# A change to a kernel

A Trainium2 kernel in Tile. Each change is traced through the code before it is run; then its result is given, and at the end why.

## The inputs

From the reference program:

~~~python
D_MODEL = 2048
BATCH = 1
SEQ = 512
DEPTH = 1
MEM_LEN = 256
EPS = 1e-6
NEG = -1e30
BIG = 1e30
NSA_HEADS = 8
NSA_KV_HEADS = 2
NSA_GROUP = NSA_HEADS // NSA_KV_HEADS
NSA_DK = 128
NSA_DV = 128
CMP_LEN = 32
CMP_STRIDE = 16
CMP_HIDDEN = 256
SEL_BLOCK = 64
SEL_TOP = 16
WINDOW = 512
NSA_QBLOCK = 64
GLA_HEADS = 4
GLA_DK = 128
GLA_DV = 256
GLA_GATE_RANK = 16
GLA_GATE_NORM = 16.0
GLA_CHUNK = 64
D_MIX = NSA_HEADS * NSA_DV + GLA_HEADS * GLA_DV
MEM_HEADS = 4
MEM_DH = 128
D_FF = -(-8 * D_MODEL // (3 * 256)) * 256
IN_SIZES = (
    NSA_HEADS * NSA_DK,
    NSA_KV_HEADS * NSA_DK, NSA_KV_HEADS * NSA_DV,
    NSA_KV_HEADS * NSA_DK, NSA_KV_HEADS * NSA_DV,
    NSA_KV_HEADS * NSA_DK, NSA_KV_HEADS * NSA_DV,
    3 * NSA_HEADS,
    GLA_HEADS * GLA_DK, GLA_HEADS * GLA_DK,
    GLA_HEADS * GLA_DV,
    GLA_GATE_RANK,
    GLA_HEADS * GLA_DV,
)
D_IN = sum(IN_SIZES)
kernel_name = 'hymba_nsa_gla_alibi_memory_block'
~~~

The reference program's inputs, by name, type and shape:

~~~text
x: float32 [1, 512, 2048]
mem: float32 [1, 256, 2048]
g_mix: float32 [1, 2048]
w_in: float32 [1, 2048, 5672]
b_nsa_gate: float32 [1, 24]
g_q: float32 [1, 128]
g_kc: float32 [1, 128]
g_ks: float32 [1, 128]
g_kw: float32 [1, 128]
pe_k: float32 [1, 32, 128]
pe_v: float32 [1, 32, 128]
w_ck1: float32 [1, 4096, 256]
w_ck2: float32 [1, 256, 128]
w_cv1: float32 [1, 4096, 256]
w_cv2: float32 [1, 256, 128]
g_nsa_out: float32 [1, 128]
w_gk2: float32 [1, 16, 512]
b_gk: float32 [1, 512]
g_gla_out: float32 [1, 256]
w_out: float32 [1, 2048, 2048]
g_cross: float32 [1, 2048]
g_mem: float32 [1, 2048]
w_cq: float32 [1, 2048, 512]
w_ck: float32 [1, 2048, 512]
w_cv: float32 [1, 2048, 512]
g_cq: float32 [1, 128]
g_ck: float32 [1, 128]
w_co: float32 [1, 512, 2048]
g_ffn: float32 [1, 2048]
w_gu: float32 [1, 2048, 11264]
w_down: float32 [1, 5632, 2048]
~~~

## The kernel

This version passes the check below. Parts that the changes do not touch are left out, as marked.

~~~python
import math
from contextlib import ExitStack
import numpy as np
import concourse.bass as bass
import concourse.tile as tile
from concourse import mybir
from concourse._compat import with_exitstack
F32 = mybir.dt.float32
F32R = mybir.dt.float32r
U32 = mybir.dt.uint32
AF = mybir.ActivationFunctionType
OP = mybir.AluOpType
AX = mybir.AxisListType
T = 512
D = 2048
KT = D // 128
MEM = 256
NT = T // 128
D_FF = 5632
NF = D_FF // 128
KP = KT // 2
NB = D_FF // 512
AHEAD = 150
EVICT = 170
NK = NF // 2
NH = 8
GH = 4
GATE_NORM = 16.0
EPS = 1e-6
HEAD_SCALE = 128.0 ** -0.5
LEVELS = (64, 32, 16, 8, 4, 2, 1)
UM = {s: 128 + 64 * n for n, s in enumerate(LEVELS)}
POFF = (0, 128, 384, 768)
PTB = 1
MIX_ORDER = (0, 1, 4, 5, 2, 3, 8, 9, 10, 11, 12, 6, 13, 14, 15, 7)
IN_ORDER = (1, 2, 8, 3, 9, 4, 10, 5, 11, 6, 12, 7, 13)
TOFF = (0, 512, 896, 1152)
W_SUM, W_NORM, W_LEVEL = 3, 2, 2
FIRST_SUM, LAST_SUM = 70, 576
X_AT = ("KV", (3, 12, 14, 7, 15, 13, 2, 1, 0, 8)), ("KS", (11, 4, 5, 6)), ("q1", (9,)), ("on", (10,))
OC = "M", "M", "on", "KV"
SV = {}
# ... lines 43 to 48 left out
NSV = _n
@with_exitstack
def hybrid_block(ctx: ExitStack, tc: tile.TileContext, x_t, mem_t, sv, cmat, umask, w_a, w_r67, w_v, w_vg, w_v3,
                 w_vsw, w_gk2, w_c1, w_c2, w_out, w_cq, w_ck, w_cv, w_co, w_gu, w_down, y_t):
    nc = tc.nc
    V, S, G, PE = nc.vector, nc.scalar, nc.gpsimd, nc.tensor
    const = ctx.enter_context(tc.tile_pool(name="const", bufs=1))
    held = ExitStack()
    pool_b = held.enter_context(tc.tile_pool(name="sbb", bufs=1))
    first = ExitStack()
    pool = first.enter_context(tc.tile_pool(name="sba", bufs=1, side="right"))
    LATE = {"X", "P", "PH", "PL", "Q", "n", "e", "st", "ss", "sm", "mn", "cf"}
    dram = ctx.enter_context(tc.tile_pool(name="dram", bufs=8, space=bass.MemoryType.DRAM))
    psp = ctx.enter_context(tc.tile_pool(name="ps", bufs=1, space=bass.MemoryType.PSUM))
    def sb(shape, tag, bufs, dt=F32):
        return (pool_b if tag in LATE else pool).tile(shape, dt, name=tag, tag=tag, bufs=bufs)
    def small(tag, bufs):
        return sb([128, 32], tag, bufs)
    def triple(tag):
        return small(tag, 2)[:, :3 * NT].rearrange("p (a i) -> p a i", i=NT)
    for tag, n, bufs in (("wh", 1024, 3), ("wl", 1024, 3), ("w", 1024, 4), ("KS", 544, 4)):
        sb([128, n], tag, bufs, F32R if tag in ("wh", "wl") else F32)
    ones_r = pool.tile([128, 128], F32R, name="ones_r")
    for tag, bufs in (("KV", 12), ("on", 3), ("q1", 2), ("rs", 1)):
        sb([128, 512], tag, bufs)
    cm = pool.tile([128, 640], F32, name="cm")
    vc = pool.tile([96, 256], F32R, name="vc")
# ... lines 76 to 78 left out
    def bank(tag):
        return psp.tile([128, 512], F32, name=tag, tag=tag, bufs={"mm": 3, "s": 2, "t": 2, "o": 1}[tag])
    BUFS = {"X": 32, "KV": 12, "M": 4, "Q": 4, "st": 6, "e": 2, "q1": 2, "n": 3, "on": 3, "rs": 1, "ss": 1}
    def row(tag, dt=F32):
        return sb([128, 512], tag, BUFS[tag], dt)
    last_mm = [None]
    def mm(*args, **kw):
        last_mm[0] = PE.matmul(*args, **kw)
    class Flows:
        def __init__(self):
            self.now, self.live, self.marks = 0, [], []
        def start(self, gen):
            f = [0, gen]
            self.live.append(f)
            self.step(f)
        def step(self, f):
            try:
                f[0] = self.now + next(f[1])
            except StopIteration:
                self.live.remove(f)
        def tick(self):
            self.now += 1
            while self.marks and self.marks[0][0] <= self.now:
                self.marks.pop(0)[1]()
            for f in list(self.live):
                if f[0] <= self.now:
                    self.step(f)
        def until(self, ready):
            while not ready():
                self.tick()
        def drain(self):
            self.until(lambda: not self.live)
    flows = Flows()
    td = [dram.tile([128, 2048], F32, name="td", tag="td", bufs=NK) for kp in range(NK)]
    def add_quarters(j, accumulate):
        dst = [td[i % NK][:, 1024 * (i // NK):1024 * (i // NK) + 1024] for i in (j, j - NK)]
        def go():
            if accumulate:
                i = G.dma_start(dst[0], dst[1] if j >= NK else w_down[1, j], accum_op=OP.add, max_dma_last_dim=2048)
            else:
                i = G.dma_start(dst[0], w_down[0 if j >= NK else 3, j % NK])
            tc.add_manual_dep(i.ins, last_mm[0].ins.name,
                              mybir.DependencyInfo(mybir.DependencyClass.Sync, mybir.DependencyReason.DATA),
                              reason="in its turn")
        return go
    gu0 = [dram.tile([128, 2048], F32, name="gu0", tag="gu0", bufs=KP) for kp in range(KP)]
    def add_block(kp, k):
        d = gu0[kp]
        def go():
            if k == 0:
                i = G.dma_start(d, w_gu[0, kp])
            else:
                dst, src = ((d[:, 512:1536], w_gu[0, kp, :, 1024:2048]), (d[:, 1536:2048], d[:, 512:1024]),
                            (d[:, 0:512], d[:, 1536:2048]))[k - 1]
                i = G.dma_start(dst, src, accum_op=OP.add, max_dma_last_dim=2048)
            tc.add_manual_dep(i.ins, last_mm[0].ins.name,
                              mybir.DependencyInfo(mybir.DependencyClass.Sync, mybir.DependencyReason.DATA),
                              reason="in its turn")
# ... lines 137 to 142 left out
    def split(hi, lo, src, gain=None):
        if gain is None:
            S.copy(hi, src)
            V.tensor_sub(lo, src, hi)
        else:
            S.activation(hi, src, AF.Copy, scale=gain)
            V.scalar_tensor_tensor(lo, src, gain, hi, op0=OP.mult, op1=OP.subtract)
    def split_row(src, gain=None, tag="X"):
        pair = row(tag, F32R), row(tag, F32R)
        split(*pair, src, gain)
        return pair
    class Weights:
        def __init__(self, src, cols, cut=1024, ahead=400, raws=(), step=1024):
            self.src, self.cols, self.cut, self.step, self.raws, self.parts = src, cols, cut, step, raws, []
            if ahead:
                with tc.high_priority(offset=ahead):
                    while len(self.parts) * cut < cols:
                        self.load()
        def load(self):
# ... lines 162 to 168 left out
            for b in range(0, n, self.step):
                c = slice(b, min(b + self.step, n))
                nc.sync.dma_start(raw[:, c], self.src[:, a + c.start:a + c.stop])
                split(hi[:, c], lo[:, c], raw[:, c])
            self.parts.append((hi, lo))
        def __call__(self, a, n):
            if a // self.cut == len(self.parts):
                self.load()
            hi, lo = self.parts[a // self.cut]
            c = a % self.cut
            return hi[:, c:c + n], lo[:, c:c + n]
    def mm3(ps, lhs, rhs, start, stop, again=False):
        mm(ps, lhs[0], rhs[0], start=start, stop=False, skip_group_check=again)
        mm(ps, lhs[0], rhs[1], start=False, stop=False, skip_group_check=again)
        mm(ps, lhs[1], rhs[0], start=False, stop=stop, skip_group_check=again)
    def part(pair, a, n):
        return pair[0][:, a:a + n], pair[1][:, a:a + n]
    held_vecs = const.tile([128, 192], F32, name="vecs")
    vecs = held_vecs[:, :NSV]
    ident = const.tile([128, 128], F32, name="ident")
    gates = pool.tile([128, NT, 24], F32, name="gates")
    fold = pool.tile([128, 64], F32, name="fold")
    nc.sync.dma_start(vecs, sv)
    S.preload_act_table_set("natural_log_exp_and_others")
    dist, cdist = cm[:, 0:512], cm[:, 512:640]
    def vec(name, i=0, p=slice(0, 128)):
        a = SV[name][0] + i
        return vecs[p, a:a + 1]
    eps, one = vec("eps"), vec("one")
    ones = pool.tile([128, 64], F32, name="ones")
# ... lines 199 to 205 left out
    def inv_rms(dst, src, n, tmp):
        S.activation(dst, src, AF.Ln, bias=eps, scale=1.0 / n)
        S.activation(dst, dst, AF.Exp, scale=-0.5)
        S.activation(tmp, dst, AF.Square)
        V.scalar_tensor_tensor(tmp, src, n * EPS, tmp, op0=OP.add, op1=OP.mult)
        V.tensor_scalar(tmp, tmp, -0.5 / n, 1.5, op0=OP.mult, op1=OP.add)
        V.tensor_mul(dst, dst, tmp)
    def column_sums(sq, cols=T, tag="n", ps="s", wait=1):
        hi, lo = row(tag, F32R)[:, :cols], row(tag, F32R)[:, :cols]
        split(hi, lo, sq)
        yield wait
        ps = bank(ps)[:, :cols]
        mm(ps, ones_r, hi, start=True, stop=False)
        mm(ps, ones_r, lo, start=False, stop=True)
        return ps
    def token_norm(ss, n, cols=T):
        rs = row("rs")[:, :cols]
        ps = yield from column_sums(ss, cols)
        inv_rms(rs, ps, n, row("n")[:, :cols])
        return rs
    def token_norm_col(ss, n, tiles, more=None):
        ps = bank("s")
        for i in range(tiles):
            mm(ps[:, i:i + 1], ss[:, 128 * i:128 * i + 128], one, start=True, stop=more is None)
            if more is not None:
                mm(ps[:, i:i + 1], more[:, 128 * i:128 * i + 128], one, start=False, stop=True)
        rc = const.tile([128, 8], F32, name="rc", tag="rc", bufs=4)[:, :tiles]
        inv_rms(rc, ps[:, :tiles], n, const.tile([128, 32], F32, name="rt", tag="rt", bufs=1)[:, :tiles])
        return rc
    def head_norm(ps, rs, gain, dst, cols=T):
# ... lines 236 to 250 left out
    def wide(dt=F32):
        return sb([128, 544], "KS", 4, dt)
    def project(w, src, cols=T, m=128):
        ps = bank("mm")
        for kt in range(len(src)):
            mm3(ps[:m, :cols], w(m * kt, m), src[kt], start=kt == 0, stop=kt == len(src) - 1)
            if kt % (2 * T // cols) == 1:
                flows.tick()
        return ps[:m, :cols]
    def natural(src, lhs, cols, n, before=None, after=None, tags=("mm", "mm", "o", "mm"), each=1):
        banks_ = [bank(tags[i]) for i in range(n // each)]
        acc = [banks_[i // each][:, cols * (i % each):cols * (i % each) + 512 // each] for i in range(n)]
        for kq in range(4):
# ... lines 264 to 266 left out
            for k in range(4):
                kt = 4 * kq + k
                for i in range(n):
                    mm3(acc[i][:, :cols], lhs(kt, i), w(cols * k, cols), start=kt == 0 and i % each == 0,
                        stop=kt == KT - 1 and i % each == each - 1)
                    if i % 2:
                        flows.tick()
# ... lines 274 to 276 left out
    def natural_end(acc, a, b, r, dst):
        out = []
        for i, t in enumerate(acc):
            d = dst(i)
            out.append(d)
            if isinstance(d, tuple):
                split(*d, t[:, a:b], r[:, i:i + 1])
            else:
                S.activation(d, t[:, a:b], AF.Copy, scale=r[:, i:i + 1])
        return out
    mg = []
    squares = []
    def load_mem(kt):
        t = row("st")
        nc.sync.dma_start(t, mem_t[:, MEM * kt:MEM * kt + 512])
        pair = row("X", F32R), row("X", F32R)
        for k in range(2):
            p = part(pair, MEM * k, MEM)
            split(*p, t[:, MEM * k:MEM * k + MEM], vec("g_mem", kt + k))
            mg.append(p)
        squares.append(t)
    def add_squares(ss):
        while squares:
            if ss is None:
                ss = row("ss")
                S.activation(ss, squares.pop(0), AF.Square)
            else:
                sq = row("n")
                S.activation(sq, squares.pop(0), AF.Square)
                V.tensor_add(ss, ss, sq)
        return ss
    mem = {"ss": None}
    def mem_before(kq):
        if kq == 3:
            while len(mg) < KT:
                load_mem(len(mg))
            mem["ss"] = add_squares(mem["ss"])
            flows.start(mem_norm())
    def mem_after(kq):
        with tc.high_priority(offset=-40):
            mem["ss"] = add_squares(mem["ss"])
    def mem_lhs(kt, i):
        if kt == len(mg):
            load_mem(kt)
        return part(mg[kt], 128 * i, 128)
    memkv = {}
    def keep(t, tag, bufs):
        d = dram.tile([128, 512], F32, name=tag, tag=tag, bufs=bufs)
        G.dma_start(d, t)
        return d
    def spill(t):
        d = dram.tile([128, 512], F32, name="spill")
        G.dma_start(d, t)
        return d
    def mem_norm():
        s = mem["ss"][:, :MEM]
        V.tensor_add(s, s, mem["ss"][:, MEM:])
        r = yield from token_norm(s, D, MEM)
        mem["rs"] = r[:, None, :].to_broadcast([128, 2, MEM])
        mem["col"] = token_norm_col(s, D, 2)
    def mem_values(acc):
        while "col" not in mem:
            yield 1
        for i, t in enumerate(natural_end(acc, 0, 512, mem["col"], lambda i: row("Q"))):
            memkv["v", i] = spill(t)
    def mem_keys(a, ps):
        while "rs" not in mem:
            yield 1
        ck = row("Q")
        yield from head_norm(ps, mem["rs"], vec("g_ck"), ck)
        memkv["k", a] = spill(ck)
    acc_v = [bank("mm"), bank("o")]
    acc_k = [bank("t"), bank("t")]
    for kq in range(4):
# ... lines 351 to 356 left out
        for k in range(4):
# ... lines 358 to 361 left out
            for h in range(4):
                mm3(acc_k[h // 2][:, MEM * (h % 2):MEM * (h % 2) + MEM], wk(512 * k + 128 * h, 128), mg[kt],
                    start=kt == 0 and h % 2 == 0, stop=kt == KT - 1 and h % 2 == 1)
            flows.tick()
        mem_after(kq)
    flows.start(mem_values(acc_v))
    for a in range(2):
        flows.start(mem_keys(a, acc_k[a]))
    nc.sync.dma_start(ident, cmat[:, 0:128])
    nc.sync.dma_start(cm, cmat[:, 128:768])
    xg = []
    ss = row("ss")
    def load_x(kt):
        xr = row("st")
        with tc.high_priority(offset=100):
            nc.sync.dma_start(xr, x_t[:, kt, :])
        xg.append(split_row(xr, vec("g_mix", kt)))
        if kt == 0:
            S.activation(ss, xr, AF.Square)
        else:
            sq = row("n")
            S.activation(sq, xr, AF.Square)
            V.tensor_add(ss, ss, sq)
    def x_ahead(kq):
        while len(xg) < min(4 * kq + 4, KT):
            load_x(len(xg))
        if kq == 3:
            flows.start(x_norm())
    def x_lhs(kt, i):
        return part(xg[kt], 128 * i, 128)
    norm = {}
    def x_norm():
        norm["row"] = yield from token_norm(ss, D)
        norm["col"] = token_norm_col(ss, D, NT)
# ... lines 396 to 404 left out
    for i in range(2):
        nc.sync.dma_start(um[i], umask[:, 512 * i:512 * i + 512])
    nc.sync.dma_start(gkr, w_gk2)
    def in_tile(n):
        return project(Weights(w_a[n], 2048), xg)
    def gate_logits(acc):
# ... lines 411 to 429 left out
        for i in range(NT):
            PE.transpose(pg[:96, 128 * i:128 * i + 128], al[:, i, :96], ident)
        S.copy(ga, pg[:96])
        V.tensor_sub(ga[32:64], pg[32:64], ga[32:64])
# ... lines 434 to 439 left out
    vl.append(v23)
    V.tensor_add(fold, ident[:, :64], ident[:, 64:])
    mix = [None] * KT
    glas = []
    def gla_head(h, qk):
        c, u = row("KV"), row("KV")
        while "ga" not in norm:
            yield 1
        pz = bank("s")
        mm(pz, gk2[:, 128 * h:128 * h + 128], ga, start=True, stop=True)
        b = vec("b_gk", h)
        t1 = row("n")
# ... lines 452 to 463 left out
        V.tensor_sub(u.rearrange("p (n s) -> p n s", s=64), e64[:, :, None].to_broadcast([128, 8, 64]), c8)
        while len(qk) < 2:
            yield 1
        q, k = qk
        at = sb([128, 1280], "P", 2)
        G.memset(at[:, :512], 0.0)
        diag = at[:, :512].rearrange("p (j i) -> p j i", i=128)
        def place(s, ps):
            if s == 0:
                m = um[0][:, 0:128][:, None, :].to_broadcast([128, NT, 128])
                V.copy_predicated(diag, m, ps.rearrange("p (j i) -> p j i", i=128))
                return
            c = UM[s]
            m = um[c // 512][:, c % 512:c % 512 + 64].rearrange("p (n s) -> p n s", s=s)
            k = 64 // s
            d = at[:, :512].rearrange("p (j n t s) -> p j n t s", j=NT, t=2, s=s)[:, :, :, 1]
            V.copy_predicated(d, m[:, None].to_broadcast([128, NT, k, s]),
                              ps[:, :256].rearrange("p (j n s) -> p j n s", j=NT, s=s))
        yield 1
        ps = bank("s")
        for j in range(NT):
            b = slice(128 * j, 128 * j + 128)
            mm(ps[:, b], k[:, b], q[:, b], start=True, stop=True)
        place(0, ps)
        def level(s, ex):
            def v(t):
                return t.rearrange("p (n t s) -> p n t s", t=2, s=s)
            V.tensor_mul(v(ex)[:, :, 0], v(k)[:, :, 0], v(ex)[:, :, 0])
            V.tensor_mul(v(ex)[:, :, 1], v(q)[:, :, 1], v(ex)[:, :, 1])
            return ex
        def prepare(s):
# ... lines 495 to 499 left out
            if s > 64:
# ... lines 501 to 508 left out
                if s == 128:
                    V.tensor_add(e128, ev[:, :, 0], ev[:, :, 1])
            elif s < 64:
                c3 = c.rearrange("p (n s) -> p n s", s=2 * s)
                V.tensor_sub(ex.rearrange("p (n s) -> p n s", s=2 * s), c3,
# ... lines 514 to 519 left out
        def products(s, qk):
            ps = bank("s")
            if s == 256:
                mm(ps[:, 0:256], qk[:, 0:128], qk[:, 256:512], start=True, stop=True)
                mm(ps[:, 256:512], qk[:, 128:256], qk[:, 256:512], start=True, stop=True)
                V.tensor_copy(at[:, 640:1152], ps)
            elif s == 128:
                mm(ps[:, 0:128], qk[:, 0:128], qk[:, 128:256], start=True, stop=True)
                mm(ps[:, 128:256], qk[:, 256:384], qk[:, 384:512], start=True, stop=True)
                V.tensor_copy(at[:, 512:640], ps[:, 0:128])
                V.tensor_copy(at[:, 1152:1280], ps[:, 128:256])
            else:
                for j in range(NT):
                    blk = qk[:, 128 * j:128 * j + 128]
                    mm(ps[:, 64 * j:64 * j + 64], blk, blk.rearrange("p (n t s) -> p n t s", t=2, s=s)[:, :, 1],
                       start=True, stop=True)
                place(s, ps)
        before = None
# ... lines 538 to 594 left out
    def compress_unit(acc, which, lu, halves):
        w = Weights(w_c1[which, lu], 2048)
        for l in range(8):
            c = 128 * (l % 4)
            hi, lo = w(256 * l, 256)
            both = (acc[:, :256], halves[l // 4][:, c:c + 128], hi)
            high = (acc[:64, :256], halves[l // 4][:, c:c + 64], lo)
            first, last = lu == 0 and l == 0, lu == 3 and l == 7
            for i, m in enumerate((both, high) if first else (high, both)):
                mm(*m, start=first and i == 0, stop=last and i == 1)
            if l % 4 == 3:
                flows.tick()
    def compress_end(acc):
# ... lines 608 to 610 left out
        pre = acc[:64, 256:]
        mm(pre, fold, a, start=True, stop=True)
        h1 = row("q1")[:64, :256]
        S.activation(h1, pre, AF.Exp, scale=-1.0)
# ... lines 615 to 619 left out
        for m in range(2):
            PE.transpose(pt[:, 64 * m:64 * m + 64], h1[:, 128 * m:128 * m + 128], ident[:64, :64])
        ht = sb([128, 2, 64], "ht", 1)
        V.tensor_copy(ht, pt[:, :128].rearrange("p (m n) -> p m n", n=64))
        yield 1
        return ht
    def short_rows(n):
        us = []
        for kv in range(2):
            ps = in_tile(n + kv)
            u = row("KV")
            V.tensor_mul(u, ps, rs)
            us.append(u)
        return us
    c2 = row("st").rearrange("p (a m d) -> p a m d", a=2, m=2)
    nc.sync.dma_start(c2, w_c2)
    keys = [[None, None], [None, None]]
    done = set()
    def finish(gen, name):
        yield from gen
        done.add(name)
# ... lines 641 to 678 left out
    def nsa_head(h, ps):
# ... lines 680 to 687 left out
        for i in range(NT):
            mm(pn[:, i:i + 1], sq[:, 128 * i:128 * i + 128], one, start=True, stop=True)
        qs = triple("qs")
        sc, sl, neg = qs[:, 0], qs[:, 1], qs[:, 2]
# ... lines 692 to 697 left out
        yield W_NORM
        while not {"kc", ("k", 0, kv), ("k", 1, kv)} <= done or h and ("s", h - 1) not in done:
            yield 1
        sm = triple("sm")
        mn = triple("mn")
        cf = triple("cf")
        def coefficients(b):
            V.reciprocal(cf[:, b, :], sm[:, b, :])
            V.tensor_mul(cf[:, b, :], cf[:, b, :], gates[:, :, 3 * h + b])
        pc, pc3 = sb([128, NT, 32], "pc", 1), sb([128, NT, 3, 32], "pc3", 1)
        def visible(i, s):
            V.scalar_tensor_tensor(pc[:, i], cdist[:, 32 * i:32 * i + 32], sl[:, i:i + 1], s, op0=OP.mult, op1=OP.add)
        def weigh_blocks():
            V.tensor_reduce(mn[:, 0, :], pc, axis=AX.X, op=OP.min)
            V.tensor_sub(pc, mn[:, 0, :][:, :, None].to_broadcast([128, NT, 32]), pc)
            V.tensor_mul(pc, pc, sc[:, :, None].to_broadcast([128, NT, 32]))
            S.activation(pc, pc, AF.Exp)
            V.reduce_sum(sm[:, 0, :], pc, axis=AX.X)
            coefficients(0)
            V.tensor_mul(pc3, pc[:, :, None, :].to_broadcast([128, NT, 3, 32]),
                         cf[:, 0, :][:, :, None, None].to_broadcast([128, NT, 3, 32]))
        ps_ = []
        def scale(b):
            coefficients(1 + b)
            for i in range(NT):
                n = 128 * (i + 1)
                pi = ps_[b][:, POFF[i]:POFF[i] + n]
                V.tensor_scalar(pi, pi, cf[:, 1 + b, i:i + 1], None, op0=OP.mult)
        for b in range(2):
            p = sb([128, 1280], "P", 2)
            ps_.append(p)
            for i in range(NT):
# ... lines 730 to 733 left out
                q = part(qn, 128 * i, 128)
                c = 32 if b == 0 and i < 3 else 0
                mm3(s[:, :c + n], q, part(keys[b][kv], 0 if b or c else 32, c + n), start=True, stop=True)
                if c and i == 0:
                    mm3(s[:, 160:192], part(qn, 384, 128), part(keys[0][kv], 0, 32), start=True, stop=True)
                    visible(3, s[:, 160:192])
                if c:
# ... lines 741 to 750 left out
        done.add(("s", h))
        while "vc" not in done or h and ("a", h - 1) not in done:
            yield 1
        pct = bank("t")
        for i in range(NT):
            PE.transpose(pct[:96, 128 * i:128 * i + 128], pc3[:, i].rearrange("p r n -> p (r n)"), ident)
        pcs = row("e", F32R)[:96]
        S.copy(pcs, pct[:96])
        V.tensor_sub(pcs[64:], pct[64:96], pcs[64:])
        o = None
        for b in range(2):
            pt = sb([128, 1280], "PH", PTB, F32R), sb([128, 1280], "PL", PTB, F32R)
            def turn(j):
                n = 128 * (NT - j)
                tp = bank("t")
                for i in range(j, NT):
                    PE.transpose(tp[:, 128 * (i - j):128 * (i - j) + 128],
                                 ps_[b][:, POFF[i] + 128 * j:POFF[i] + 128 * j + 128], ident)
                split(*part(pt, TOFF[j], n), tp[:, :n])
            def weigh(j):
                n = 128 * (NT - j)
                mm3(o[:, 128 * j:], part(vsw[j], 256 * b + 128 * kv, 128), part(pt, TOFF[j], n),
                    start=False, stop=b == 1 and j == NT - 1)
            turn(0)
            yield 2
            if b == 0:
                o = bank("o")
                mm(o, vc[:, 128 * kv:128 * kv + 128], pcs, start=True, stop=False)
            for j in range(1, NT):
                turn(j)
# ... lines 781 to 801 left out
    def swish_gate(m, ps):
        t = row("st")
        G.dma_start(t, mix[8 + m])
        r1, e = row("q1"), row("st")
        V.tensor_mul(r1, ps, rs)
        S.activation(e, r1, AF.Exp, scale=-1.0)
        S.activation(e, e, AF.Ln, bias=one)
        S.activation(e, e, AF.Exp, scale=-1.0)
        V.tensor_mul(r1, r1, e)
        V.tensor_mul(t, t, r1)
        mix[8 + m] = spill(t) if m < 6 else t
    for n in IN_ORDER:
        ps = in_tile(16 + n)
# ... lines 815 to 819 left out
    ps = [bank("mm") for _ in range(2)]
# ... lines 821 to 834 left out
    for tag, ms in X_AT:
        for m in ms:
            xs[m] = wide()[:, :T] if tag == "KS" else row(tag)
            nc.sync.dma_start(xs[m], x_t[:, m, :])
    ss = row("ss")
    x1g = []
    for m in range(KT):
        ps = project(Weights(w_out[m], 2048), mixp)
# ... lines 843 to 861 left out
    def cross_norm(ss):
        yield 1
        r = token_norm_col(ss, D, NT)
        r2 = const.tile([128, 8], F32, name="rc", tag="rc", bufs=4)[:, :4]
        V.tensor_mul(r2, r, r)
        rc.extend((r, r2))
    def cross_head(h, ps):
# ... lines 869 to 874 left out
        for i in range(NT):
            mm(pn[:, i:i + 1], sq[:, 128 * i:128 * i + 128], one, start=True, stop=True)
        cf = triple("cf")
        sc, tmp, v = cf[:, 0], cf[:, 1], cf[:, 2]
# ... lines 879 to 883 left out
        for a in range(2):
            yield 1
            s = bank("s")
            for i in range(2):
                mm3(s[:, MEM * i:MEM * i + MEM], part(q, 128 * (2 * a + i), 128), part(ckp, MEM * h, MEM),
                    start=True, stop=True)
            p = row("e")
            two = slice(2 * a, 2 * a + 2)
            V.tensor_reduce(mn[:, 0, two], s.rearrange("p (i n) -> p i n", i=2), axis=AX.X, op=OP.max, negate=True)
            V.tensor_mul(mn[:, 0, two], mn[:, 0, two], sc[:, two])
            for i in range(2):
# ... lines 895 to 905 left out
        for b in range(2):
            tp = bank("t")
            for i in range(NT):
                c = MEM * (i % 2) + 128 * b
                PE.transpose(tp[:, 128 * i:128 * i + 128], halves[i // 2][:, c:c + 128], ident)
            pt = sb([128, 1280], ("PH", "PL")[b], PTB)[:, :512]
            (S.copy if b else V.tensor_copy)(pt, tp)
# ... lines 913 to 923 left out
    def co_part(ps, m, hs):
        for h in hs:
            mm3(ps, co[m // 2](512 * (m % 2) + 128 * h, 128), oc[h], start=h == 0, stop=h == 3)
# ... lines 927 to 935 left out
    held.close()
    BUFS2 = {"T2": 8, "raw": 3, "qh": 5, "ql": 4, "PA": 16, "PB": 17, "C": 8, "pad": 1}
    COLS2 = {"raw": 2048, "qh": 1024, "ql": 1024, "PB": 1280, "pad": 24}
    pools2 = {}
    def open_pool(names, **side):
        p = ctx.enter_context(tc.tile_pool(name="s" + names[0], bufs=1, reuse_waits="tile", **side))
        for n in names:
            pools2[n] = p
            sb2(n)
    def sb2(tag, dt=F32):
        return pools2[tag].tile([128, COLS2.get(tag, 512)], dt, name=tag, tag=tag, bufs=BUFS2[tag])
    sb1 = sb2
    def split_cols(raw, a, n):
        hi, lo = sb1("qh", F32R), sb1("ql", F32R)
        split(hi[:, :n], lo[:, :n], raw[:, a:a + n])
        return hi, lo
    open_pool(("PA", "PB"))
    for m in range(4):
        co_part(ps4[m], m, (3,))
    ssd = [dram.tile([128, 512], F32, name="ss", tag="ss", bufs=2) for _ in range(2)]
    combos, x2d = [], []
    def begin_combos(m, x):
        if m % 2 == 0:
            combos.append(sb2("PB"))
        both = combos[-1]
        S.activation(both[:, 512 * (m % 2):512 * (m % 2) + 512], x, AF.Copy, scale=vec("g_ffn", m))
        if m % 2:
            first = sb2("PA", F32R), sb2("PA", F32R)
            combos[-1] = [first, None, both]
            q = both[:, :1024].rearrange("p (a c) -> p a c", a=2)[:, :, :256]
            split(*[t.rearrange("p (a c) -> p a c", a=2) for t in first], q)
    def sums(kp):
        def go():
            t = combos[kp][2]
            a0, a1, b0, b1, s1 = [t[:, 256 * i:256 * i + 256] for i in range(5)]
            V.tensor_sub(s1, b1, a1)
            V.tensor_sub(a1, a0, a1)
            V.tensor_add(a0, s1, a0)
            V.tensor_sub(b0, a0, b0)
            rest = sb2("PB", F32R), sb2("PB", F32R)
            combos[kp][1] = rest
            split(*rest, t)
        return go
    def factor(kp, a, i):
        return part(combos[kp][a > 1], 256 * (0, 1, 3, 4, 0, 1, 2)[a] + 128 * i, 128)
    def product(banks, kp, a, w, start, stop, again):
        for i in range(2):
            mm3(banks[i], factor(kp, a, i), w, start=start, stop=stop, again=again)
    def weights_a(kp):
        with tc.high_priority(offset=60):
            raw = sb([128, 1024], "w", 4)
            nc.sync.dma_start(raw[:, 0:512], w_gu[0, kp, :, 1536:2048])
            nc.sync.dma_start(raw[:, 512:1024], w_gu[0, kp, :, 0:512])
            hi, lo = sb([128, 1024], "wh", 3, F32R), sb([128, 1024], "wl", 3, F32R)
            split(hi, lo, raw)
        return part((hi, lo), 0, 512), part((hi, lo), 512, 512)
    b1, bp = [bank("t"), bank("t")], [bank("s"), bank("s")]
    wa = {}
    def unsummed(kp):
        for banks, a in ((b1, 0), (bp, 1)):
            product(banks, kp, a, wa[kp][a], kp == 0, kp == KP - 1, False)
    def square(m):
        sq = xs[m - 2] if m > 1 else row(("rs", "q1")[m])
        S.activation(sq, xs[m], AF.Square)
        if m < 2:
            G.dma_start(ssd[m], sq)
        else:
            G.dma_start(ssd[m % 2], sq, accum_op=OP.add)
    for m in range(KT):
# ... lines 1005 to 1011 left out
        if m % 4 == 0:
            x2d.append(dram.tile([128, 2048], F32, name="x2", tag="x2", bufs=4))
        S.dma_start(x2d[-1][:, 512 * (m % 4):512 * (m % 4) + 512], x)
        if m % 2 and m < 13:
            co.append(Weights(w_co[m // 2 + 2], 1024, ahead=60))
        begin_combos(m, x)
        if m % 2:
            wa[m // 2] = weights_a(m // 2)
            if m > 2:
                unsummed(m // 2 - 1)
                sums(m // 2 - 1)()
        square(m)
    unsummed(KP - 1)
    sums(KP - 1)()
    first.close()
    open_pool(("T2", "qh", "raw", "ql", "pad"), side="right")
    open_pool(("C",))
    kept = [None] * KP
    def weights_1(n, kp):
        raw = sb1("raw")
        nc.sync.dma_start(raw[:, :1536], w_gu[n, kp, :, 512:2048])
        V.tensor_add(raw[:, 0:1024], raw[:, 0:1024], raw[:, 512:1536])
        a = split_cols(raw, 0, 1024)
        V.tensor_add(raw[:, 1536:2048], raw[:, 0:512], raw[:, 1024:1536])
        kept[kp] = sb1("T2")
        S.copy(kept[kp], raw[:, 1536:2048])
        b = split_cols(raw, 1024, 1024)
        return part(b, 512, 512), part(b, 0, 512), part(a, 0, 512), part(a, 512, 512)
    def weights_2(n, kp):
        raw = sb1("raw")
        nc.sync.dma_start(raw[:, :1024], w_gu[n, kp, :, 0:1024])
        V.tensor_add(raw[:, 1024:1536], raw[:, 0:512], kept[kp])
        a = split_cols(raw, 0, 1024)
        b = split_cols(raw, 1024, 512)
        return part(a, 0, 512), part(b, 0, 512), part(a, 512, 512)
    def weights_b(kp):
        raw = sb1("raw")
        nc.sync.dma_start(raw[:, :1536], gu0[kp][:, 512:2048])
        a = split_cols(raw, 0, 1024)
        b = split_cols(raw, 1024, 512)
        return part(b, 0, 512), part(a, 0, 512), part(a, 512, 512)
    def weights_c(kp):
        raw = sb1("raw")
        nc.sync.dma_start(raw[:, 0:512], gu0[kp][:, 0:512])
        nc.sync.dma_start(raw[:, 512:1024], w_gu[0, kp, :, 512:1024])
        a = split_cols(raw, 0, 1024)
        return part(a, 0, 512), part(a, 512, 512)
    PHASE_1 = (4, 0, 5, 3)
    PHASE_2 = (1, 2, 6)
    def phase(load, banks, plan, middle, last, fresh, ahead, extra, fence=(), by_pair=False):
        ws = {}
        def weights(kp):
            with tc.high_priority(offset=AHEAD if kp > 1 else ahead), ExitStack() as behind:
                if kp == 2:
                    for i in fence:
                        behind.enter_context(tc.issue_after(i.ins))
                ws[kp] = load(kp)
        for kp in range(2):
            weights(kp)
        head = [(p, kp) for p in range(len(plan)) for kp in range(2)]
        for p, kp in sorted(head, key=lambda h: h[1]) if by_pair else head:
            product(banks[p], kp, plan[p], ws[kp][p], fresh and kp == 0, False, not fresh)
        for kp in range(2, KP):
            weights(kp)
            for p in last if kp == KP - 1 else middle:
                product(banks[p], kp, plan[p], ws[kp][p], False, kp == KP - 1, not fresh)
            for go in extra.get(kp, ()):
                go()
    GRP = [range(g, min(g + 2, NB)) for g in range(0, NB, 2)]
    hd = [dram.tile([128, 7 * 512 * len(g)], F32, name="h", tag=f"h{g[0]}", bufs=1) for g in GRP]
    def turn(hs, n, k, tag="s"):
        def go():
            ps = [bank(tag), bank(tag)]
            for f in range(2):
                c = 256 * k + 128 * f
                for i in range(NT):
                    PE.transpose(ps[f][:, 128 * i:128 * i + 128], hs[i][:, c:c + 128], ident)
            e, o, a, b = [sb1("T2") for _ in range(4)]
            S.copy(e, ps[0])
            S.copy(o, ps[1])
            x, y = slice(0, 256), slice(256, 512)
            V.tensor_sub(a[:, x], e[:, y], o[:, y])
            V.tensor_sub(b[:, x], e[:, x], e[:, y])
            V.tensor_sub(a[:, y], a[:, x], e[:, x])
            V.tensor_add(b[:, y], o[:, x], a[:, y])
            d = hd[n // 2].rearrange("q (p c) -> q p c", p=7)
            c = 512 * (n % 2) + 256 * k
            S.dma_start(d[:, 0, c:c + 256], e[:, x])
            for p, t in ((1, o), (3, a), (5, b)):
                S.dma_start(d[:, p:p + 2, c:c + 256], t.rearrange("q (p c) -> q p c", p=2))
        return go
    rc2 = None
    hs = None
    def norm_2():
        nonlocal rc2
        ss = [sb2("C") for _ in range(2)]
        for t, d in zip(ss, ssd):
            G.dma_start(t, d)
        with tc.issue_after(last_mm[0].ins):
            rc2 = token_norm_col(ss[0], D, NT, ss[1])
        n2 = const.tile([128, 8], F32, name="rc", tag="rc", bufs=4)[:, :NT]
        V.tensor_scalar(n2, rc2, -1.0, None, op0=OP.mult)
        rc2 = rc2, n2
    fence = ()
    for n in range(NB):
        if n == 0:
            u, c11 = [sb2("C") for _ in range(2)], [sb2("C") for _ in range(2)]
            with tc.high_priority(offset=2 * EVICT):
                for i in range(2):
                    fa = S.copy(u[i], b1[i])
                for i in range(2):
                    fv = V.tensor_add(c11[i], u[i], bp[i])
            bu, b2, b3 = [bank("mm"), bank("mm")], [bank("mm"), bank("o")], [bank("t"), bank("t")]
            phase(weights_b, (bu, b2, b3), (4, 5, 3), (1, 2, 0), (0, 1, 2), True, AHEAD, {KP - 3: [norm_2]}, (fa, fv),
                  True)
        else:
            b1 = c11 = [bank("mm"), bank("mm")]
            bu = [bank("s"), bank("s")]
            b2 = [bank("t"), bank("t")]
            b3 = [bank("mm"), bank("o")]
            phase(lambda kp: weights_1(n, kp), (bu, b1, b2, b3), PHASE_1, (2, 3, 1, 0), (1, 0, 2, 3), True, AHEAD, {},
                  fence)
            u = [sb2("C") for _ in range(2)]
        c22 = [sb2("C") for _ in range(2)]
        with tc.high_priority(offset=EVICT):
            for i in range(2):
                if n:
                    fa = S.copy(u[i], b1[i])
                V.tensor_sub(u[i], u[i], bu[i])
            for i in range(2):
                V.tensor_add(c22[i], u[i], b2[i])
            for i in range(2):
                fv = V.tensor_add(c22[i], c22[i], b3[i])
        extra = {}
        if hs:
            extra = {2: [turn(hs, n - 1, 0)], 4: [turn(hs, n - 1, 1)]}
        if n == 0:
            phase(weights_c, (b2, b3), (2, 6), (0, 1), (0, 1), False, AHEAD, {}, (fv,))
        else:
            phase(lambda kp: weights_2(n, kp), (b1, b2, b3), PHASE_2, (1, 0, 2), (0, 1, 2), False, AHEAD, extra,
                  (fa, fv))
        g1, g2 = [sb2("C") for _ in range(2)], [sb2("C") for _ in range(2)]
        with tc.high_priority(offset=EVICT):
            for i in range(2):
                fa = S.activation(g1[i], c11[i], AF.Silu, scale=rc2[0][:, i:i + 1])
            for i in range(2):
                V.tensor_add(g2[i], u[i], b2[i])
            for i in range(2):
                fv = V.tensor_add(u[i], u[i], b3[i])
        fence = fa, fv
        for i in range(2):
            S.activation(g2[i], g2[i], AF.Silu, scale=rc2[0][:, 2 + i:3 + i])
        for i in range(2):
            V.scalar_tensor_tensor(g1[i], u[i], rc2[1][:, i:i + 1], g1[i], op0=OP.mult, op1=OP.mult)
        for i in range(2):
            V.scalar_tensor_tensor(g2[i], c22[i], rc2[1][:, 2 + i:3 + i], g2[i], op0=OP.mult, op1=OP.mult)
        hs = g1 + g2
    STEPS = ((6,), (0, 3), (4, 5), (1, 2))
    quad = [(i, j) for i in range(2) for j in range(2)]
    groups, dw = {}, {}
    def load_h(step, g):
        for a in STEPS[step]:
            n = 512 * len(GRP[g])
            raw = sb2("PB")
            nc.sync.dma_start(raw[:, :n], hd[g][:, a * n:a * n + n])
            hi, lo = sb2("PB", F32R), sb2("PB", F32R)
            split(hi[:, :n], lo[:, :n], raw[:, :n])
            groups[a, g] = hi, lo
    def load_w(step, kp):
        with tc.high_priority(offset=AHEAD):
            raw = sb1("raw")
            x, y = raw[:, :1024], raw[:, 1024:]
            if step == 0:
                nc.sync.dma_start(x, w_down[3, kp])
                nc.sync.dma_start(y, w_down[3, kp + 1])
            elif step == 1:
                nc.sync.dma_start(x, w_down[0, kp])
                nc.sync.dma_start(y, w_down[1, kp])
            elif step == 2:
                nc.sync.dma_start(raw, td[kp])
                x, y = y, x
            else:
                nc.sync.dma_start(x, w_down[2, kp])
                nc.sync.dma_start(y, td[kp][:, 1024:])
            w = [split_cols(raw, 0, 1024)]
            if step % 2:
                V.tensor_add(y, x, y)
            w.append(split_cols(raw, 1024, 1024))
            if step == 2:
                w.reverse()
            if step == 0:
                dw[0, kp], dw[0, kp + 1] = w[:1], w[1:]
            else:
                dw[step, kp] = w
    def down_product(step, r, kp, which):
        a, c = STEPS[step][r], 256 * (kp % 4)
        fresh = (step, r) != (2, 0)
        for x in which:
            i, j = quad[x]
            mm3(banks[r][x], part(groups[a, kp // 4], c + 128 * i, 128), part(dw[step, kp][r], 512 * j, 512),
                start=fresh and kp == 0, stop=kp == NK - 1, again=not fresh)
    res = {}
    def turn_x2(m, raw):
        b, j = m // 8, m % 8 // 4
        if m % 8 == 0:
            res[1, b] = [sb1("T2") for _ in range(4)]
            if b:
                res[0, b] = [sb2("C") for _ in range(4)]
            else:
                res[0, b] = [sb2("PA") for _ in range(4)]
        ps = bank("t")
        for i in range(NT):
            c = 512 * (m % 4) + 128 * i
            PE.transpose(ps[:, 128 * i:128 * i + 128], raw[:, c:c + 128], ident)
        for i in range(NT):
            S.copy(res[i // 2, b][2 * (i % 2) + j][:, 128 * (m % 4):128 * (m % 4) + 128], ps[:, 128 * i:128 * i + 128])
    def store(x, a, b):
        i, j = quad[x]
        c = 1024 * b + 512 * j
        nc.sync.dma_start(y_t[2 * a + i, :, c:c + 512], res[a, b][x])
    def gather(op, a, b, src, x, last=False):
        op(res[a, b][x], res[a, b][x], src[x])
        if last:
            store(x, a, b)
    def gather_all(*steps):
        for s in steps:
            for x in range(4):
                gather(*s[:4], x, *s[4:])
    ADD, SUB = V.tensor_add, V.tensor_sub
    SETS = ("mm", "o", "t", "t"), ("s", "s", "mm", "mm")
    banks = [None, [bank(t) for t in SETS[1]]]
    for g in range(len(GRP) - 1):
        load_h(0, g)
    for step, plan in enumerate(STEPS):
        rs_ = range(len(plan))
        if step == 0:
            banks[0] = banks[1]
        elif step == 1:
            banks = [[bank(t) for t in SETS[r]] for r in rs_]
        elif step == 2:
            banks[1] = [bank(t) for t in SETS[1]]
        else:
            banks = [[bank(t) for t in SETS[r]] for r in rs_]
        for kp in range(NK):
            if step or kp % 2 == 0:
                load_w(step, kp)
            if kp in (1, NK - 1):
                for r in rs_ if kp == 1 else reversed(rs_):
                    for x in range(4):
                        for k in (kp - 1, kp):
                            down_product(step, r, k, (x,))
                        if step == 3 and kp == NK - 1:
                            gather(ADD, *((0, 0), (1, 0))[r], banks[r], x, True)
            elif 1 < kp < NK - 2:
                for r in rs_:
                    down_product(step, r, kp, range(4))
            if step == 0 and kp % 2 and 5 <= kp < 21:
                for m in (kp - 5, kp - 4):
                    if m % 4 == 0:
                        raw = sb1("raw")
                        nc.sync.dma_start(raw, x2d[m // 4])
                    turn_x2(m, raw)
            if step == 0 and kp in (2, 4):
                turn(hs, NB - 1, kp // 2 - 1, "t")()
            if step == 0 and kp == 11:
                load_h(0, len(GRP) - 1)
            if step < 3 and kp % 4 == 3:
                load_h(step + 1, kp // 4)
        if step < 3:
            load_h(step + 1, len(GRP) - 1)
        if step == 0:
            gather_all((ADD, 0, 1, banks[0]))
        elif step == 1:
            gather_all((ADD, 0, 0, banks[0]), (ADD, 0, 1, banks[1]), (ADD, 1, 1, banks[1]))
        elif step == 2:
            u = [sb2("C") for x in range(4)]
            for x in range(4):
                S.copy(u[x], banks[0][x])
            gather_all((SUB, 1, 1, banks[1]), (ADD, 1, 0, banks[1]),
                       (SUB, 1, 1, u, True), (SUB, 0, 1, u, True), (ADD, 1, 0, u))
_OUT = (4, 128, 2048)
def _a_tiles(w):
    k, n = w.shape
    return np.ascontiguousarray(w.reshape(k // 128, 128, n // 128, 128).transpose(2, 1, 0, 3)).reshape(
        n // 128, 128, k)
def _b_group(w):
    return np.ascontiguousarray(w.reshape(4, 4, 128, w.shape[1]).transpose(0, 2, 1, 3)).reshape(4, 128, -1)
def _constants():
    f = np.float32
    p = np.arange(128)
    cm = np.zeros((128, 768), f)
    cm[:, 0:128] = np.eye(128, dtype=f)
    d = p[:, None] + 384 - np.arange(512)[None, :]
    cm[:, 128:640] = np.where(d >= 0, d, 1e33)
    t = p[:, None, None] + 128 * np.arange(4)[None, :, None]
    n = np.arange(32)[None, None, :]
    cd = np.where((t >= 16 * n + 31) & (n < 31), t - (16 * n + 15.5), 1e33)
    cm[:, 640:768] = cd.reshape(128, 128)
    j, i = p[:, None], p[None, :]
    um = np.zeros((128, 1024), np.uint32)
    um[:, :128] = j == i
    for s in LEVELS:
        late = p[p % (2 * s) >= s][None, :]
        um[:, UM[s]:UM[s] + 64] = (j // (2 * s) == late // (2 * s)) & (j % (2 * s) < s)
    return cm, um
def _pack(inputs):
    a = {k: np.asarray(v) for k, v in inputs.items()}
    f = np.float32
    w_in = a["w_in"][0]
    cols = {}
    o = 0
    for name, n in (("q", 1024), ("k_c", 256), ("v_c", 256), ("k_s", 256), ("v_s", 256), ("k_w", 256), ("v_w", 256),
                    ("g", 24), ("q_l", 512), ("k_l", 512), ("v_l", 1024), ("a_l", 16), ("r_l", 1024)):
        cols[name] = w_in[:, o:o + n]
        o += n
    tiles = []
    for h in range(GH):
        tiles += [cols["q_l"][:, 128 * h:128 * h + 128], cols["k_l"][:, 128 * h:128 * h + 128]]
    for name in ("k_c", "v_c", "k_s", "k_w", "q"):
        tiles.append(cols[name])
    tiles.append(cols["r_l"][:, :768])
    w_a = _a_tiles(np.concatenate(tiles, axis=1))
    v_l = cols["v_l"]
    w_vg = _b_group(np.concatenate([cols["a_l"], cols["g"], v_l[:, 512:768]], axis=1))
    w_gk2 = np.zeros((3, 32, 512), f)
    w_gk2[:, :16] = a["w_gk2"]
    def col(v):
        return v.reshape(-1, 128).T
    sv = np.zeros((128, NSV), f)
    def put(name, v):
        s = SV[name]
        sv[:, s[0]:s[1]] = v
    for name in ("g_mix", "g_cross", "g_mem", "g_ffn", "g_q", "g_kc", "g_ks", "g_kw", "b_gk", "g_cq", "g_ck"):
        put(name, col(a[name][0]))
    put("g_nsa", col(a["g_nsa_out"][0]))
    put("g_gla", col(a["g_gla_out"][0]))
    put("b_gate", a["b_nsa_gate"])
    put("pe_k", a["pe_k"][0].T)
    put("pe_v", a["pe_v"][0].T)
    put("eps", 1e-6)
    put("one", 1.0)
    put("valid", (np.arange(128)[:, None] + 128 * np.arange(4)[None, :] >= 31).astype(f))
    def c1(w):
        return np.ascontiguousarray(w.reshape(4, 8, 128, 256).transpose(0, 2, 1, 3)).reshape(4, 128, 2048)
    def c2(w):
        return w.reshape(2, 128, 128).transpose(1, 0, 2)
    gu = a["w_gu"][0]
    g4 = gu.reshape(KP, 2, 128, 2, NB, 512)
    wgu = np.ascontiguousarray(np.stack([g4[:, 1, :, 0], g4[:, 1, :, 1], g4[:, 0, :, 1], g4[:, 0, :, 0]], axis=2)
                               .transpose(3, 0, 1, 2, 4)).reshape(NB, KP, 128, 2048)
    dn = a["w_down"][0]
    wdn = np.ascontiguousarray(dn.reshape(NK, 2, 128, 2, 1024).transpose(1, 3, 0, 2, 4)).reshape(4, NK, 128, 1024)
    cm, um = _constants()
    return {
        "x_t": np.ascontiguousarray(a["x"][0].T.reshape(KT, 128, T).transpose(1, 0, 2)),
        "mem_t": np.ascontiguousarray(a["mem"][0].T.reshape(KT, 128, MEM).transpose(1, 0, 2)).reshape(128, KT * MEM),
        "sv": sv, "cmat": cm, "umask": um, "w_a": w_a, "w_r67": np.ascontiguousarray(cols["r_l"][:, 768:].reshape(KT, 128, 256).transpose(1, 0, 2)).reshape(128, -1),
        "w_v": _b_group(v_l[:, :512]), "w_vg": w_vg,
        "w_v3": _b_group(v_l[:, 768:]), "w_vsw": _b_group(np.concatenate([cols["v_s"], cols["v_w"]], axis=1)),
        "w_gk2": w_gk2.reshape(96, 512),
        "w_c1": np.stack([c1(a["w_ck1"][0]), c1(a["w_cv1"][0])]),
        "w_c2": np.ascontiguousarray(np.stack([c2(a["w_ck2"][0]), c2(a["w_cv2"][0])], axis=1)),
        "w_out": _a_tiles(a["w_out"][0].reshape(KT, 128, D)[list(MIX_ORDER)].reshape(D, D)), "w_cq": _a_tiles(a["w_cq"][0]), "w_ck": _b_group(a["w_ck"][0]),
        "w_cv": _b_group(a["w_cv"][0]), "w_co": np.ascontiguousarray(_a_tiles(a["w_co"][0]).reshape(8, 2, 128, 512).transpose(0, 2, 1, 3))
        .reshape(8, 128, 1024), "w_gu": wgu, "w_down": wdn,
    }
def kernel(**inputs):
    import concourse.bacc as bacc
    from concourse.bass_utils import run_bass_kernel_spmd
    arrays = _pack(inputs)
    nc = bacc.Bacc("TRN2", target_bir_lowering=False, num_devices=1, dynamic_dma_scratch_size=4096)
    args = [nc.dram_tensor(k, v.shape, mybir.dt.from_np(v.dtype), kind="ExternalInput").ap()
            for k, v in arrays.items()]
    args.append(nc.dram_tensor("out_0_dram", _OUT, F32, kind="ExternalOutput").ap())
    with tile.TileContext(nc) as tc:
        hybrid_block(tc, *args)
    r = run_bass_kernel_spmd(nc, [arrays], core_ids=[0])
    return r.results[0]["out_0_dram"].reshape(1, T, D)
~~~

## The check

Each version is built for the chip and then run in the instruction-level simulator with its race detector on. The run must end, and the outputs must be finite and agree with the reference within bounds. A version can fail by a data race, a semaphore race, a deadlock, NaN or inf, wrong values, a read of memory that it has not written, or a refusal by the build. The simulator fills memory that was never written with NaN and refuses most reads of bytes that still belong to an earlier tile. Tile gives a tile its slot at its first write; tiles of one tag take their slots in the order in which the code first writes them, while other ready work may be reordered; a deadlock over slots is found when the kernel is built.

## Change 1, to the kernel above

~~~diff
--- before.py
+++ after.py
@@ -1242,6 +1242,7 @@
     banks = [None, [bank(t) for t in SETS[1]]]
     for g in range(len(GRP) - 1):
         load_h(0, g)
+    pending = []
     for step, plan in enumerate(STEPS):
         rs_ = range(len(plan))
         if step == 0:
@@ -1256,6 +1257,8 @@
             if step or kp % 2 == 0:
                 load_w(step, kp)
             if kp in (1, NK - 1):
+                while pending:
+                    gather_all(pending.pop(0))
                 for r in rs_ if kp == 1 else reversed(rs_):
                     for x in range(4):
                         for k in (kp - 1, kp):
@@ -1265,8 +1268,8 @@
             elif 1 < kp < NK - 2:
                 for r in rs_:
                     down_product(step, r, kp, range(4))
-            if step == 0 and kp % 2 and 5 <= kp < 21:
-                for m in (kp - 5, kp - 4):
+            if step < 2 and kp % 2 and 5 <= kp < 13:
+                for m in (kp + 3 - 8 * step, kp + 4 - 8 * step):
                     if m % 4 == 0:
                         raw = sb1("raw")
                         nc.sync.dma_start(raw, x2d[m // 4])
@@ -1280,15 +1283,15 @@
         if step < 3:
             load_h(step + 1, len(GRP) - 1)
         if step == 0:
-            gather_all((ADD, 0, 1, banks[0]))
+            pending = [(ADD, 0, 1, banks[0])]
         elif step == 1:
-            gather_all((ADD, 0, 0, banks[0]), (ADD, 0, 1, banks[1]), (ADD, 1, 1, banks[1]))
+            pending = [(ADD, 0, 0, banks[0]), (ADD, 0, 1, banks[1]), (ADD, 1, 1, banks[1])]
         elif step == 2:
             u = [sb2("C") for x in range(4)]
             for x in range(4):
                 S.copy(u[x], banks[0][x])
-            gather_all((SUB, 1, 1, banks[1]), (ADD, 1, 0, banks[1]),
-                       (SUB, 1, 1, u, True), (SUB, 0, 1, u, True), (ADD, 1, 0, u))
+            pending = [(SUB, 1, 1, banks[1]), (ADD, 1, 0, banks[1]),
+                       (SUB, 1, 1, u, True), (SUB, 0, 1, u, True), (ADD, 1, 0, u)]
 _OUT = (4, 128, 2048)
 def _a_tiles(w):
     k, n = w.shape
~~~

### Trace

1. The diff, hunk by hunk.
 - Hunk 1 adds the Python list `pending`.
 - Hunk 2 runs `gather_all(pending.pop(0))` at `kp in (1, NK - 1)`, before the products. It touches `res` tiles in SBUF, the accumulator banks and the `y_t` stores.
 - Hunk 3 changes when `turn_x2` runs: steps 0 and 1, kp 5, 7, 9, 11, m = kp+3-8·step and kp+4-8·step. It touches tag "raw", PSUM tag "t", and `res` tiles of tags "T2", "C", "PA".
 - Hunk 4 turns the end-of-step gathers of steps 0, 1 and 2 into `pending` entries. The `u` copies of step 2 stay in place.

2. `pending` and its arguments. Entries are tuples such as `(ADD, 0, 1, banks[0])`, and `gather_all(*steps)` takes each tuple and unpacks `s[:4]` and `s[4:]`. A popped tuple is one step, so the call form is right. The tuple holds the list object that `banks[0]` named when it was built. Does the later rebinding change it? Step 1 does `banks = [[...]...]`, a new outer list. Step 2 does `banks[1] = [...]`, which replaces an entry of the outer list; the old inner list stays in the tuple. The tuples keep the right tiles.

3. Deferred reads against the next writes. Step 0's accumulators are `SETS[1]` = s, s, mm, mm. Step 1 asks for mm, o, t, t and s, s, mm, mm. Can a new bank be written before the old one is read? Nothing is written at kp = 0, because products run only at kp = 1 or `1 < kp < NK - 2`. At kp = 1 the `while pending` loop is traced first and the products after it. "s" has 2 slots, so step 1's s tiles wait for the gathers of step 0's s tiles, which come earlier. "mm" has 3 slots: the first mm takes the free one, the other two wait on those gathers. This is ordered and free of a cycle, provided that `res[0, 1]` is ready.

4. Is `res[0, 1]` ready in step 0? kp = 5 gives m = 8, 9; kp = 7 gives 10, 11; kp = 9 gives 12, 13; kp = 11 gives 14, 15. At m = 8, `m % 8 == 0` and b = 1, so `res[1, 1]` (T2) and `res[0, 1]` (C) are made. `raw` is loaded at m = 8 and m = 12, from `x2d[2]` and `x2d[3]`. All four columns of both j are written. The "t" banks are free of accumulators in step 0, since `banks[0] = banks[1]` is s, s, mm, mm; `turn(hs, NB - 1, ..., "t")` at kp 2 and 4 also uses and leaves them. So step 0 closes.

5. SBUF slots. T2 has 8: `turn` uses 4 each at kp 2 and 4 and lets go, then `res[1, 1]` takes 4 and, in step 1, `res[1, 0]` takes 4. C has 8: `hs` is read last by `turn` at kp = 4; `res[0, 1]` takes 4 and step 2's `u` 4. PA has 16, and its factors are done after the gate-up phases. No tag asks for more than it has.

6. Step 1 of `turn_x2`. kp = 5 gives m = 0, 1; kp = 7: 2, 3; kp = 9: 4, 5; kp = 11: 6, 7. At m = 0, b = 0, so `res[1, 0]` and `res[0, 0]` are made. Each call then does `ps = bank("t")`, and `bank` gives "t" `bufs` 2. Who holds the two t slots in step 1? `banks = [[bank(t) for t in SETS[r]] for r in rs_]` with `SETS[0] = ("mm", "o", "t", "t")`: `banks[0][2]` and `banks[0][3]`. Their first write is the product at kp = 1, x = 2 and 3, traced before the first transposes of kp = 5. So both t slots are taken when the transposes of m = 0 ask for a third.

7. When do those slots come free? STEPS[1] is (0, 3) and STEPS[2] is (4, 5). Step 2 replaces only `banks[1]`, and `fresh = (step, r) != (2, 0)` makes r = 0 of step 2 go on accumulating in the same `banks[0]`. The last access of `banks[0][2]` and `[3]` is `S.copy(u[x], banks[0][x])` at the end of step 2.

8. Could the scheduler escape by running later work before the blocked transposes? Take the chain with reordering allowed. The transposes of m = 0 wait for a t slot, released only after the step 2 `S.copy` of `banks[0][2]` or `[3]`. That copy follows step 2's products into the same bank. Those products write a bank that the deferred `gather(ADD, 0, 0, banks[0], x)` reads at kp = 1 of step 2, traced before them, so they wait for that read. The gather is `op(res[a, b][x], res[a, b][x], src[x])`: for x = 2 it reads `res[0, 0][2]`. `turn_x2` writes `res[i // 2, b][2 * (i % 2) + j]`: for i = 1, j = 0, b = 0 that is `res[0, 0][2]`, by `S.copy` from `ps` of m = 0 to 3. That `ps` is the very tile that waits. x = 3 is alike: its columns come from m = 4 to 7, behind m = 0 in the order of tag "t". The chain closes on itself through true data dependences, which no reordering removes.

9. Could the gather have come from another place? The only other readers of step 1's `banks[0]` are the products and the final copies. Putting the gathers back at the end of step 1 would not break the cycle either, because there too they read `res[0, 0][2]` and `[3]`, which the waiting `turn_x2` calls fill, and step 2's products into the t banks still follow them. In the version before the change, all 16 `turn_x2` calls ran in step 0, where t held no accumulator.

10. Remaining places, briefly. Two "raw" slots of 3 (`x2d[0]`, `x2d[1]`) would stay pinned by the blocked transposes, which narrows weight loading but is not needed for the cycle. Step 2's pending list has stores with `last=True` for (1,1) and (0,1), and step 3 stores (0,0) and (1,0); each is stored once. At kp = `NK - 1` the list is already empty. `ADD, 1, 0, u` comes before step 3's own add. The operands are VectorE ops with at most one PSUM input and SBUF output, as the PSUM page of the Trainium skill permits. None of the omitted lines lies in this part of the kernel.

11. Weighing. The deferral by itself is ordered and legal. Moving half of the `turn_x2` calls into step 1 makes them ask for a third "t" bank of two, while the holders of both wait for the results of those calls. This holds on every schedule and is met while slots are allotted, before any data could be wrong. The forecast is a slot deadlock found at the build.

Verdict before the run: it deadlocks (chance of passing: 3 in 100).

### Result

The version deadlocked.

~~~text
DeadlockException: Deadlock detected!
Tile t_16986 (needed by I-16987, InstMatmult from kernel.py::1225) is waiting for a slot of tag 't' (without tag= or offset=, a tile's tag is its name) of pool 'ps' (bufs=2); all of that tag's slots are held by t_16738, t_16739.
Tile raw_17894 (needed by I-17895, InstDMACopy from kernel.py::1191) is waiting for a slot of tag 'raw' (without tag= or offset=, a tile's tag is its name) of pool 'sT2' (bufs=3); all of that tag's slots are held by raw_16976, raw_17178, raw_17860.
Tile qh_17866 (needed by I-17868, InstTensorCopy from kernel.py::145) is waiting for a slot of tag 'qh' (without tag= or offset=, a tile's tag is its name) of pool 'sT2' (bufs=5); all of that tag's slots are held by qh_17706, qh_17716, qh_17786, qh_17820, qh_17862.
Tile ql_17863 (needed by I-17865, InstTensorTensor from kernel.py::146) is waiting for a slot of tag 'ql' (without tag= or offset=, a tile's tag is its name) of pool 'sT2' (bufs=4); all of that tag's slots are held by ql_17707, ql_17717, ql_17787, ql_17821.
Tile PB_17608 (needed by I-17610, InstTensorCopy from kernel.py::145) is waiting for a slot of tag 'PB' (without tag= or offset=, a tile's tag is its name) of pool 'sPA' (bufs=17); all of that tag's slots are held by PB_16894, PB_16895, PB_17096, PB_17097, PB_17102, PB_17103, PB_17290, PB_17291, PB_17296, PB_17297, PB_17446, PB_17447, PB_17452, PB_17453, PB_17602, PB_17603, PB_17606.
If the tiles on a line above must be live at the same time, raise bufs= for their tag or give some of them another tag.
  line 1389, in kernel: with tile.TileContext(nc) as tc:
~~~

## Trying a fix

Steps 6 to 8 found it: `t_16986` is the `turn_x2` transpose tile, and `t_16738` and `t_16739` are `banks[0][2]` and `banks[0][3]`. Step 1's accumulators fill all eight PSUM banks, so no other tag serves; both halves must turn in step 0, which has free t banks.

~~~diff
--- before.py
+++ after.py
@@ -1269,6 +1269,6 @@
                 for r in rs_:
                     down_product(step, r, kp, range(4))
-            if step < 2 and kp % 2 and 5 <= kp < 13:
-                for m in (kp + 3 - 8 * step, kp + 4 - 8 * step):
+            if step == 0 and kp % 2 and 5 <= kp < 21:
+                for m in ((kp + 3) % 16, (kp + 4) % 16):
                     if m % 4 == 0:
                         raw = sb1("raw")
~~~

The pairs at kp 5 to 19 cover m 8 to 15, then 0 to 7, before any t accumulator lives. The deferred gathers stay, each ahead of the next writes to its bank. T2 gives its 8 slots to `res[1, 1]` and `res[1, 0]`; C holds `res[0, 1]` and later `u`. The new order and the untested deferral could hide a second slot wait, but no cycle shows. Chance of passing: 93 in 100.

The patched version passed the check.

The run confirms that the cycle is gone and the deferred gathers pass; nothing ran on a chip. The patch cures the fault for the check and gives up spreading `turn_x2` over two steps. "must turn in step 0" is too strong: at step 1's kp = 0 the t slots are still unwritten, an untested place. "before any t accumulator lives" holds for the down projection only: `b2` used t earlier.

## Why change 1 failed

The rule comes from the code and the message: a tag deadlocks when tiles hold all its slots and their last use depends on the tile that waits. Before the change all 16 `turn_x2` calls ran in step 0, whose accumulators `SETS[1]` hold no "t" slot, so every transpose tile found one and came free after its `S.copy` calls.

On a chip. The build stops while the instructions are being ordered, so no program exists and nothing reaches a chip.

The trace in hindsight. The forecast was right, and steps 6 to 8 decided it. One step is false in a detail. Step 3 says "products run only at kp = 1 or `1 < kp < NK - 2`"; they also run at kp = `NK - 1` = 21, for kp 20 and 21. Its conclusion about kp = 0 stands. The failing run settles the doubt about reordering in step 8. Step 10's pinned "raw" slots fit the message, which shows all three held, though which loads hold them is only likely. The patched version passed with the deferral in place, which agrees with step 11 that the deferral by itself is ordered. No step rested on left-out lines.

To carry over. When a helper that takes a tile of a tag is moved to another phase, list which tiles hold that tag's slots there and until which last use. If they fill the tag, check whether that use depends on the helper's own result.
